# A change to a kernel

A Trainium2 kernel in raw Bass. Each change is traced through the code before it is run; then its result is given, and at the end why.

## The inputs

From the reference program:

~~~python
D_MODEL = 1024
BATCH = 1
SEQ = 512
DEPTH = 1
DEC_BATCH = 8
DEC_SEQ = 16
PAST_LEN = 1024
CHUNK = 64
GM_CHUNK = 128
GM_HEADS = 8
GM_HEAD_DIM = 128
GM_WIDTH = GM_HEADS * GM_HEAD_DIM
SSD_HEADS = 16
SSD_HEAD_DIM = 64
SSD_WIDTH = SSD_HEADS * SSD_HEAD_DIM
SSD_GROUPS = 2
SSD_STATE = 128
CONV_W = 4
CONV_DIM = SSD_WIDTH + 2 * SSD_GROUPS * SSD_STATE
D_MIX = GM_WIDTH + SSD_WIDTH
D_IN_PROJ = 2 * GM_WIDTH + SSD_WIDTH + CONV_DIM + SSD_HEADS
D_FF = 2816
N_MOD = 9
EPS = 1e-6
kernel_name = "hymba_gmlp_ssd_macaron_adaln_stream"
_drawn_inputs = setup_inputs
def setup_inputs(seed: int = 0) -> dict:
    key = jax.random.key(seed)
    ks = jax.random.split(key, 25)
    f32 = jnp.float32
    def nrm(k, shape, s):
        return jax.random.normal(k, shape, f32) * s
    dt0 = jnp.exp(jax.random.uniform(ks[17], (DEPTH, SSD_HEADS), f32, math.log(1e-3), math.log(1e-1)))
    return {
        "x_prompt": nrm(ks[0], (BATCH, SEQ, D_MODEL), 1.0),
        "x_sample": nrm(ks[1], (DEC_BATCH, DEC_SEQ, D_MODEL), 1.0),
        "state_ssm": nrm(ks[2], (DEPTH, DEC_BATCH, SSD_HEADS, SSD_HEAD_DIM, SSD_STATE), 0.1),
        "state_conv": nrm(ks[3], (DEPTH, DEC_BATCH, CONV_W - 1, CONV_DIM), 0.5),
        "c_prompt": nrm(ks[4], (BATCH, D_MODEL), 1.0),
        "c_sample": nrm(ks[5], (DEC_BATCH, D_MODEL), 1.0),
        "w_ada": nrm(ks[6], (DEPTH, D_MODEL, N_MOD * D_MODEL), 0.5 * D_MODEL ** -0.5),
        "b_ada": nrm(ks[7], (DEPTH, N_MOD * D_MODEL), 0.02),
        "norm_g": 1.0 + nrm(ks[8], (DEPTH, 3, D_MODEL), 0.02),
        "ffn_w1": nrm(ks[9], (DEPTH, 2, D_MODEL, 2 * D_FF), D_MODEL ** -0.5),
        "ffn_w2": nrm(ks[10], (DEPTH, 2, D_FF, D_MODEL), D_FF ** -0.5),
        "w_in": nrm(ks[11], (DEPTH, D_MODEL, D_IN_PROJ), D_MODEL ** -0.5),
        "gm_norm_g": 1.0 + nrm(ks[12], (DEPTH, GM_WIDTH), 0.02),
        "gm_ws": nrm(ks[13], (DEPTH, GM_HEADS, GM_CHUNK, GM_CHUNK), GM_CHUNK ** -0.5),
        "gm_b": 1.0 + nrm(ks[14], (DEPTH, GM_HEADS, GM_CHUNK), 0.02),
        "conv_w": nrm(ks[15], (DEPTH, CONV_W, CONV_DIM), CONV_W ** -0.5),
        "conv_b": nrm(ks[16], (DEPTH, CONV_DIM), 0.02),
        "dt_bias": dt0 + jnp.log(-jnp.expm1(-dt0)),
        "a_log": jnp.log(jax.random.uniform(ks[18], (DEPTH, SSD_HEADS), f32, 1.0, 16.0)),
        "d_skip": 1.0 + nrm(ks[19], (DEPTH, SSD_HEADS), 0.1),
        "ssd_norm_g": 1.0 + nrm(ks[20], (DEPTH, SSD_WIDTH), 0.02),
        "w_out": nrm(ks[21], (DEPTH, D_MIX, D_MODEL), D_MIX ** -0.5),
        "final_norm_g": 1.0 + nrm(ks[22], (D_MODEL,), 0.02),
        "w_ada_final": nrm(ks[23], (D_MODEL, 2 * D_MODEL), 0.5 * D_MODEL ** -0.5),
        "b_ada_final": nrm(ks[24], (2 * D_MODEL,), 0.02),
    }
def setup_inputs(seed=0):
    import zlib
    import numpy as np
    out = dict(_drawn_inputs(seed))
    spreads = {}
    factors = {'gm_norm_g': 8.398,
     'gm_b': 46.035,
     'd_skip': 5.295,
     'ssd_norm_g': 32.939,
     'final_norm_g': 2.875,
     'b_ada_final': 2.833}
    for name, (base, spread) in spreads.items():
        noise = np.random.default_rng([zlib.crc32(name.encode()), seed]).standard_normal(out[name].shape)
        drawn = base * np.exp(spread * noise) if base else spread * noise
        out[name] = __import__('jax').numpy.asarray(drawn.astype(out[name].dtype))
    for name, factor in factors.items():
        out[name] = (out[name] * factor).astype(out[name].dtype)
    return out
~~~

## The kernel

This version passes the check below. Parts that the changes do not touch are left out, as marked.

~~~python
from contextlib import ExitStack
import concourse.bass as bass
from concourse import mybir
F32 = mybir.dt.float32
F32R = mybir.dt.float32r
ACT = mybir.ActivationFunctionType
ALU = mybir.AluOpType
AX = mybir.AxisListType
P = 128
D_MODEL = 1024
SEQ = 512
DEC_BATCH = 8
# ... lines 13 to 17 left out
ST = TT - 1
KD = D_MODEL // P
NSTR = 1 + DEC_BATCH
GRP = TOK // DEC_SEQ
D_FF = 2816
FF_TILES = D_FF // P
PARTS = (4, 4, 4, 4, 3, 3)
PART0 = (0, 4, 8, 12, 16, 19)
PLAIN = 3
KQ = KD // 2
WB = KQ * P
SLOTS = 7
HEADS = 16
# ... lines 31 to 33 left out
QUAD = 32
# ... lines 35 to 68 left out
ADA_MAIN = N_MOD * D_MODEL // ADA_COLS
# ... lines 70 to 72 left out
def trunk_program(nc, x_prompt, x_sample, state_ssm, state_conv, c_prompt, c_sample, w_ada, b_ada, norm_g,
# ... lines 74 to 81 left out
    def sem(name):
        return top.enter_context(nc.semaphore(name))
# ... lines 84 to 87 left out
    raw = [sb("raw0", [P, 4 * WB], stack=wbuf)]
# ... lines 89 to 100 left out
    after = sb("after", [P, 2, P])
# ... lines 102 to 108 left out
    xadd = sb("xadd", [P, TOK])
# ... lines 110 to 113 left out
    c_f32 = sb("c_f32", [P, KD, QUAD])
    quadsum = sb("quadsum", [P, QUAD])
    vecs = sb("vecs", [P, 3, HEADS])
# ... lines 117 to 140 left out
    s1w = sb("s1w", [P, WB], stack=reg)
    s2w = sb("s2w", [P, WB], stack=reg)
# ... lines 143 to 196 left out
    sb("below_y", [P, 2 * KQ * TOK], stack=reg)
# ... lines 198 to 203 left out
    U_Z = U_X + CT
    U_V = U_Z + KD
    U_OG = U_V + 2 * KD
# ... lines 207 to 218 stand in the diff
    s_in, g_in = ada_in[0:2], ada_in[2:4]
    d_mm, d_row, d_tr, d_sum = sem("d_mm"), sem("d_row"), sem("d_tr"), sem("d_sum")
    ch_mm, ch_row, ch_tr, ch_sum = (
        sem("ch_mm"), sem("ch_row"), sem("ch_tr"), sem("ch_sum"))
    mod_ready = sem("mod_ready")
    w_in_sb = [sem(f"w_in_sb{i}") for i in range(2)]
# ... lines 225 to 231 stand in the diff
    acc_free = [sem(f"acc_free{i}") for i in range(2)]
    x_ready = sem("x_ready")
    hhi_ready, hid_ready = sem("hhi_ready"), sem("hid_ready")
# ... lines 235 to 279 left out
    def kxn(w, k, n):
        return w[:, 0:k * n].rearrange("p (k n) -> p k n", n=n)
# ... lines 282 to 286 left out
    def half_of(ap, h):
        return ap[:, h * HALF:(h + 1) * HALF]
# ... lines 289 to 321 left out
    def hn_f(f):
        kk, odd = f % KQ, f // KQ
# ... lines 324 to 332 left out
    def t34_f(kk):
        return (xadd, rT)[kk % 2]
# ... lines 335 to 349 left out
    w1 = ffn_w1[0].rearrange("a (k p) n -> a p k n", p=P)
# ... lines 351 to 359 left out
    N_PAIR = FF_TILES
    PART_OF = [part for part, kh in enumerate(PARTS) for _ in range(kh)]
    BLK_PAIR, BLK_DOWN, JOB_PAIR, JOB_DOWN, JOB_END = [], [], [], [], []
    for part, kh in enumerate(PARTS):
        for _ in range(kh):
            BLK_PAIR.append(JOB_END[-1] if JOB_END else 0)
            JOB_PAIR.append(len(JOB_END))
            JOB_END.append(BLK_PAIR[-1] + (4 if len(BLK_PAIR) <= PLAIN else SLOTS))
        BLK_DOWN.append(JOB_END[-1])
        JOB_DOWN.append(len(JOB_END))
        JOB_END += [BLK_DOWN[-1] + KQ, BLK_DOWN[-1] + KD]
    NB, JOBS = JOB_END[-1], len(JOB_END)
    SLOT0, RAW0 = (2, 4), (0, 1)
    BLOCK = {}
    for p, b in enumerate(BLK_PAIR):
        for j in range(4 if p < PLAIN else SLOTS):
            BLOCK[b + j] = ("plain" if p < PLAIN else "wino", p, j)
    for part, b in enumerate(BLK_DOWN):
        for d in range(KD):
            BLOCK[b + d] = ("down", part, d)
    DUO_ROWS = ({1: 0, 2: 1, 5: 2, 7: 3, 9: 4, 11: 5, 13: 6, 15: 7, 16: 8, 18: 9, 19: 10, 21: 11}, {3: 16, 7: 17})
    def job_of(b):
        kind, p, j = BLOCK[b]
        return JOB_PAIR[p] if kind != "down" else JOB_DOWN[p] + j // KQ
    def raw_of(fi, r):
        return (r + RAW0[fi]) % 2
    def raw_count(fi, r):
        n = 0
# ... lines 388 to 397 stand in the diff
        if kind == "down":
            c = j % KQ
# ... lines 400 to 413 stand in the diff
        return fi == 1 and PARTS[part] == KQ - 1
    LOWS_BESIDE = ((0,), (), (), (1,), (2,), (3,), (4,), (5, 6, 7))
    def down_halves(fi, part, d):
# ... lines 417 to 465 left out
    def wait(eng, s, v):
        if not isinstance(v, int) or v > 0:
            eng.wait_ge(s, v)
    block = top.enter_context(nc.Block())
    @block.sync
    def _(sp):
        def first_col(col):
            return col if isinstance(col, int) else sp.snap(col)
        def load_unit(n, i, rows, col):
            col = first_col(col)
            wait(sp, wlo_done, n - 1 + i * 2)
            if isinstance(i, int) and n < 2:
                sp.wait_ge(blk_lo, JOB_END[JOBS - 2])
            k = KD
            sp.dma_start(kxn(wraw[n % 2], k, P), rows[:, :, bass.ds(col, P)]).then_inc(w_in_sb[n % 2], 16)
        def load_duo(duo, js=range(2)):
            m = ADA_FIRST + 2 * duo
            src, c = (wada, m) if m < ADA_MAIN else (wadaf, m - ADA_MAIN)
            if duo == DUO_GAP[0] + 1:
                sp.wait_ge(blk_done, BLK_DOWN[-1])
            elif not lane_of(duo):
                wait(sp, d_mm, duo)
            for j in js:
                sp.dma_start(kxn(duo_raw(duo, j), KD, ADA_COLS),
                             src[:, :, (c + j) * ADA_COLS:(c + j + 1) * ADA_COLS]).then_inc(duo_in(duo, j)[0], 16)
        def load_job(fi, r):
            w = raw[raw_of(fi, r)]
            done = raw_in[raw_of(fi, r)]
            if r >= 2:
                sp.wait_ge(blk_lo, fi * NB + JOB_END[r - 2])
            if r in JOB_PAIR:
                p = JOB_PAIR.index(r)
# ... lines 498 to 503 stand in the diff
            sp.dma_start(kxn(w, kh, WB), w2[fi, :, h0:h0 + kh, c:c + WB]).then_inc(done, 16)
        def load_ffn(fi, r0, duos):
            for r in range(r0, JOBS):
# ... lines 507 to 509 left out
        def load_two(n, src, col):
            def two(i):
                for d in range(2):
                    load_unit(n + d, i, src, i * (2 * P) + (col + d * P))
            return two
        def load_first(s):
# ... lines 516 to 521 left out
            sp.dma_start(kxn(ada_raw[r], KD, ADA_COLS),
                         wada[:, :, m * ADA_COLS:(m + 1) * ADA_COLS]).then_inc(ada_in[r], 16)
        sp.dma_start(c_row[0:1, :], c_prompt).then_inc(c_in, 16)
        sp.dma_start(c_row[1:NSTR, :], c_sample).then_inc(c_in, 16)
        for c in range(TT):
            src = x_prompt[0, c * P:(c + 1) * P, :] if c < ST else x_sample.rearrange("b t d -> (b t) d")
            sp.dma_start(x_row[c][:, :], src).then_inc(x_in[c], 16)
# ... lines 529 to 534 left out
        sp.wait_ge(c_tr, 1)
# ... lines 536 to 543 left out
        sp.wait_ge(blk_lo, NB)
# ... lines 545 to 571 left out
        sp.dma_start(gm_g[:, :], gm_norm_g[0].partition_broadcast(P)).then_inc(mix_in, 16)
        sp.dma_start(gm_bias[:, :], gm_b[0].rearrange("h t -> (h t)").partition_broadcast(P)).then_inc(mix_in, 16)
# ... lines 574 to 598 left out
    def _(pool):
# ... lines 600 to 604 left out
        st.done(nc.gpsimd.affine_select(out=ident[:, :], in_=ident[:, :], pattern=[[-1, P]],
                                        compare_op=ALU.not_equal, fill=1.0, base=0, channel_multiplier=1))
# ... lines 607 to 621 left out
        def norm_samples(m, used0, shift, scale):
# ... lines 623 to 633 left out
            for j in range(KD):
# ... lines 635 to 642 left out
                per_stream = [modc[:, q + f, 1:NSTR].unsqueeze(2).broadcast_to([P, DEC_BATCH, DEC_SEQ])
                              for q in (scale, shift)]
                if m == 0:
                    pool.wait_ge(mod_ready, j // 2 + 1)
                    st.done(nc.gpsimd.tensor_tensor(out=tv, in0=tv, in1=per_stream[0], op=ALU.mult))
                    nc.gpsimd.tensor_tensor(out=tv, in0=tv, in1=per_stream[1], op=ALU.add).then_inc(tms_ready, 1)
                    continue
                if m == 3 and j:
                    pool.wait_ge(prod_ready, 2 * KD + j + 1)
                    st.done(nc.gpsimd.tensor_tensor(out=tv, in0=tv, in1=per_stream[0], op=ALU.mult))
                    nc.gpsimd.tensor_tensor(out=tv, in0=tv, in1=per_stream[1], op=ALU.add).then_inc(tms_ready, 1)
# ... lines 654 to 658 left out
                st.done(nc.gpsimd.tensor_tensor(out=t, in0=t, in1=rT[:, SEQ:TOK], op=ALU.mult))
                to = tv
                if m == 1:
                    to = by_stream(tmp[f % 2][:, SEQ:TOK])
# ... lines 663 to 669 stand in the diff
        pool.wait_ge(st_tr, 3)
        for i in range(2):
            nc.gpsimd.memset(xpad[i][:, 0:CONV_W - 1], 0.0).then_inc(pad0_ready, 1)
# ... lines 673 to 682 left out
        def v_store(i):
            pool.wait_ge(vn_ready, i + 1)
            pool.dma_start(gm_v_sample[0].rearrange("b t d -> (b t) d")[:, bass.ds(i * P, P)],
                           xadd[:, ST * P:TT * P]).then_inc(v_out, 16)
# ... lines 687 to 692 stand in the diff
                              ).then_inc(tms_ready, 1)
        def z_samples(f):
            pool.wait_ge(x_ready, 2 * KD + f + 1)
            wait(pool, z_tr, f - 1)
            nc.gpsimd.tensor_tensor(out=by_stream(tmp[f % 2][:, SEQ:TOK]),
                                    in0=by_stream(xT[:, f * TOK + SEQ:(f + 1) * TOK]),
                                    in1=modc[:, 10 * KD + f, 1:NSTR].unsqueeze(2).broadcast_to(
# ... lines 700 to 703 left out
    def _(pe):
        mm = nc.tensor.matmul
        def unit(n, i, hi, lo, k_ready, ks=None):
            p, kt = n % 2, KD
            wh, wl = (kxn(weights(n, i, t, kt * P), kt, P) for t in range(2))
# ... lines 709 to 781 left out
        def to_tokens(out, src, used, v):
            wait(pe, used, v)
            for c in range(TT):
                last = nc.tensor.transpose(out[:, c * P:(c + 1) * P], src[:, c * P:(c + 1) * P], ident[:, :])
            return last
        pe.wait_ge(pool_step, 2)
        pe.wait_ge(c_silu, 1)
        for k in range(KD):
            last = mm(pB[:, k * NSTR:(k + 1) * NSTR], c_sil[0:NSTR, k * P:(k + 1) * P], ident[0:NSTR, 0:NSTR],
                      start=True, stop=True)
        last.then_inc(c_tr, 1)
# ... lines 793 to 800 left out
        pe.wait_ge(setup_in, 16 * 7)
        mm(pB[:, BANK:BANK + MODT], b_row[0:MODT, :], ident[0:MODT, 0:MODT], start=True, stop=True)
        mm(pB[:, BANK + P:BANK + P + N_PAR], p_row[0:N_PAR, :], ident[0:N_PAR, 0:N_PAR],
# ... lines 804 to 810 stand in the diff
                pe.wait_ge(*duo_in(duo, j))
            if duo == 0:
                pe.wait_ge(ch_sum, ADA_FIRST)
            elif not lane_of(duo):
                pe.wait_ge(d_row, duo)
            for kk in range(KQ):
                for j in range(2):
                    for kh in range(2):
                        k, q = kh * KQ + kk, 2 * j + kh
                        last = mm(q_rows[lane_of(duo)][q * QUAD:(q + 1) * QUAD, :], c_f32[:, k, :],
                                  kxn(duo_raw(duo, j), KD, ADA_COLS)[:, k, :], start=(kk == 0), stop=(kk == KQ - 1))
# ... lines 822 to 831 left out
        def cond_rows(bank, raw):
            for k in range(KD):
                q = k % (P // QUAD)
                last = mm(ch_rows[bank][q * QUAD:(q + 1) * QUAD, :], c_f32[:, k, :], kxn(raw, KD, ADA_COLS)[:, k, :],
# ... lines 836 to 853 left out
        def plain_first(fi):
# ... lines 855 to 857 left out
            for j, k in enumerate(order):
                odd, kk = divmod(k, KQ)
# ... lines 860 to 866 left out
                for d, lo, a in ((0, 0, hn_hi), (0, 1, hn_hi), (1, 0, hn_hi), (0, 0, hn_lo), (1, 0, hn_lo), (1, 1, hn_hi)):
# ... lines 868 to 870 left out
                    if a is hn_hi and kk == 0:
                        pe.wait_ge(blk_lo if lo else blk_hi, g + b + 1)
                    ends = (d, lo, a) in ((0, 0, hn_lo), (1, 1, hn_hi))
                    w = slot_of(fi, b, lo, WB)[:, kk * P:(kk + 1) * P]
                    for h in range(2):
                        last = mm(half(acc[d], h), w, a[:, k * TOK + h * HALF:k * TOK + (h + 1) * HALF],
                                  start=(j == 0 and a is hn_hi and lo == 0), stop=(j == KD - 1 and ends))
                        if j == KD - 1 and ends:
                            last.then_inc(blk_done, 1)
        def plain_pair(fi, p):
            b = BLK_PAIR[p]
            for d in range(2):
                for odd in range(2):
                    j = 2 * d + odd
                    pe.wait_ge(blk_lo, fi * NB + b + j + 1)
                    if odd == 0:
                        pe.wait_ge(silu_done if d == 0 else hidp_done, fi * N_PAIR + p)
# ... lines 888 to 895 left out
                    last.then_inc(blk_done, 1)
        def product(fi, b, out, block, first):
            pe.wait_ge(blk_lo, fi * NB + b + 1)
# ... lines 899 to 904 left out
            last.then_inc(blk_done, 1)
        def wino_pair(fi, p, cols):
            b, n, x = BLK_PAIR[p], wino_before(fi, p), x_bank[p % 2]
            pe.wait_ge(silu_done, fi * N_PAIR + p - 1)
# ... lines 909 to 911 left out
            if p == PLAIN:
                pe.wait_ge(silu_done, fi * N_PAIR + p)
                pe.wait_ge(t_ready, 6 * fi + KQ)
# ... lines 915 to 926 left out
            if p == PLAIN:
                pe.wait_ge(t_ready, 6 * fi + KQ + 2)
# ... lines 929 to 932 left out
        def first_downs(fi, part):
            b, kt, third = fi * NB + BLK_DOWN[part], PARTS[part], third_beside(fi, part)
            other = kt - 1 if kt == KQ - 1 else kt - 2
            pe.wait_ge(hid_ready, fi * N_PAIR + PART0[part] + kt - 1)
            for stretch in range(2):
                for d in range(3 if third else 2):
# ... lines 939 to 943 left out
                    if 0 in ks:
                        pe.wait_ge(blk_lo, b + d + 1)
                        if d == 0:
                            wait(pe, down_used, (fi * len(PARTS) + part) * KD)
                        elif d == 1:
                            pe.wait_ge(c_sum, 3 * (wino_before(fi, PART0[part] + kt - 1) + 1))
                    elif d == 0:
                        pe.wait_ge(hid_ready, fi * N_PAIR + PART0[part] + kt)
# ... lines 952 to 959 left out
                    if kt - 1 in ks:
                        last.then_inc(blk_done, 1)
# ... lines 962 to 973 left out
        def shift_row(kind, fs=range(KD)):
            pe.wait_ge(down_used, 2 * len(PARTS) * KD - 1 + kind)
# ... lines 976 to 979 left out
        def down(fi, part, d):
            b, kt, a = BLK_DOWN[part] + d, PARTS[part], down_halves(fi, part, d)
            before = (fi * len(PARTS) + part) * KD
            pe.wait_ge(blk_lo, fi * NB + b + 1)
            if d == 1:
                pe.wait_ge(c_sum, 3 * (wino_before(fi, PART0[part] + kt - 1) + 1))
# ... lines 986 to 995 left out
            for j, (k, t, h) in enumerate(ks):
                if j in turned:
                    z_tile(turned[j])
                if d == 0 and t == 0 and h == 0 and k in (0, kt - 1):
                    pe.wait_ge(hid_ready, fi * N_PAIR + PART0[part] + (kt if k else kt - 1))
# ... lines 1001 to 1005 left out
            last.then_inc(blk_done, 1)
# ... lines 1007 to 1050 left out
        def conv_tr_tile(p, i, j, src=None):
            pe.wait_ge(xcv_ready, i * 2 + (j + 1))
            to_tokens(pB, tmp[p] if src is None else src, conv_tr_used, i * 2 + j).then_inc(conv_tr, 1)
# ... lines 1054 to 1294 left out
    def _(act):
        st = Steps(act, act_step)
        A = nc.scalar.activation
        def hi(n, i=0):
# ... lines 1299 to 1302 left out
            if isinstance(i, int) and n < 2:
                act.wait_ge(blk_done, NB - 3 + n)
            if not isinstance(i, int) or n + 2 * i not in (U_X + 2, U_OG + 2):
                wait(act, unit_done, i * 2 + (n - 1))
            A(weights(n, i, 0, w), wraw[p][:, 0:w], ACT.Copy).then_inc(whi_done, 1)
        def done(n, i=0):
            act.wait_ge(unit_done, i * 2 + (n + 1))
        def blk(fi, b):
            if b >= NB:
# ... lines 1312 to 1318 stand in the diff
                act.wait_ge(blk_done, fi * NB + b - SLOTS + 1)
# ... lines 1320 to 1325 stand in the diff
              ).then_inc(rms_sqrt, 1)
        def copy_r(m):
            src = pC if m else acc[0]
            act.wait_ge(r_tr, 2 * m + 1)
            A(rT[:, SEQ:TOK], src[:, SEQ:TOK], ACT.Copy).then_inc(rs_ready, 1)
            act.wait_ge(r_tr, 2 * m + 2)
            A(rT[:, 0:SEQ], src[:, 0:SEQ], ACT.Copy).then_inc(rinv_ready, 1)
        def sqrt_table():
            A(warm[:, :], eps_t[:, :], ACT.Sqrt)
        def z_prompt(f):
            wait(act, z_tr, f - 1)
            A(tmp[f % 2][:, 0:SEQ], xT[:, f * TOK:f * TOK + SEQ], ACT.Copy, scale=modc[:, 10 * KD + f, 0:1]
              ).then_inc(prod_ready, 1)
        def z_row(f):
            act.wait_ge(z_tr, f + 1)
            A(y_row[:, :, f * P:(f + 1) * P], z_bank_of(f)[:, 0:TOK].rearrange("p (c n) -> p c n", c=TT), ACT.Copy
              ).then_inc(z_rowed, 1)
        def last_square(m, ready):
            act.wait_ge(xhalf_ready, LAST_SQUARE[m] + 1)
            A(half_of(sq, 0), half_of(tile(xT, KD - 1), 0), ACT.Square).then_inc(sqhalf_ready, 1)
            act.wait_ge(x_ready, ready)
            A(half_of(sq, 1), half_of(tile(xT, KD - 1), 1), ACT.Square).then_inc(sq_ready, 1)
# ... lines 1348 to 1356 left out
        def shifted(fi, order, j, shift):
# ... lines 1358 to 1361 left out
            A(t, t, ACT.Identity, bias=modc[:, k, 0:1], scale=modc[:, KD + k, 0:1]).then_inc(hnf_ready, 1)
        def high(fi, order, j):
            act.wait_ge(hnf_ready, fi * KD + j + 1)
            act.wait_ge(tms_ready, tms0[0] + j + 1)
            A(tile(hn_hi, order[j]), hn_f(order[j]), ACT.Copy).then_inc(nhi_ready, 1)
        def norm_first():
            def row(s):
                act.wait_ge(ch_mm, s + 1)
                wait(act, ch_tr, s - 1)
                A(ada_row[s % 2][:, :], ch_rows[s % 2], ACT.Copy).then_inc(ch_row, 1)
# ... lines 1372 to 1395 left out
        def norm_ffn(shift):
            order = [j // 2 + KQ * (j % 2) for j in range(KD)]
# ... lines 1398 to 1406 left out
        act.wait_ge(c_in, 32)
        A(c_sil[:, :], c_row[:, :], ACT.Silu).then_inc(c_silu, 1)
        act.dma_start(b_row[0:N_MOD * KD, :], b_ada[0].rearrange("(r c) -> r c", c=P)).then_inc(setup_in, 16)
        act.dma_start(b_row[N_MOD * KD:MODT, :], b_ada_final.rearrange("(r c) -> r c", c=P)).then_inc(setup_in, 16)
        for r, src in ((R_NORM, norm_g[0].rearrange("a (r c) -> (a r) c", c=P)),
                       (R_FINAL, final_norm_g.rearrange("(r c) -> r c", c=P)),
                       (R_SSDN, ssd_norm_g[0].rearrange("(r c) -> r c", c=P)),
                       (R_CW, conv_w[0].rearrange("a (r c) -> (a r) c", c=P)),
# ... lines 1415 to 1426 stand in the diff
            act.wait_ge(tok_sq, c + 1)
            if c == 1:
                copy_c()
        act.wait_ge(masks_done, 1)
        A(rcol[:, :], rcol[:, :], ACT.Sqrt, bias=eps_t[:, 0:1], scale=1.0 / D_MODEL).then_inc(rms_sqrt, 1)
        copy_r(0)
        def duo_row(duo):
# ... lines 1434 to 1437 left out
            A(srow[:, lane * ADA_COLS:(lane + 1) * ADA_COLS], q_rows[lane], ACT.Copy).then_inc(d_row, 1)
        def t_high(fi, kk):
            act.wait_ge(t_sum, 3 * (KQ * fi + kk + 1))
            A(t_part(0, kk, 0, 1), t2_f(kk), ACT.Copy)
            A(t_part(0, kk, 1, 3), t34_f(kk)[:, :], ACT.Copy).then_inc(thi_ready, 1)
        def t1_high(fi):
            act.wait_ge(blk_done, fi * NB + BLK_PAIR[PLAIN])
            for q in range(2):
                A(hn_hi[:, 2 * q * TOK:2 * (q + 1) * TOK].rearrange("p (k x) -> p k x", k=2)[:, :, HALF:TOK],
                  t1_two(q), ACT.Copy).then_inc(thi_ready, 1)
        def hid_high(fi, p):
            act.wait_ge(hidp_done, fi * N_PAIR + p + 1)
            A(tile(hid_hi, p - PART0[PART_OF[p]]), hidp[:, :], ACT.Copy).then_inc(hhi_ready, 1)
        def plain_pair(fi, p):
            b = BLK_PAIR[p]
            if p == 1:
                t_high(fi, 1)
            act.wait_ge(blk_done, fi * NB + b + 2)
# ... lines 1456 to 1464 left out
            act.wait_ge(blk_done, fi * NB + b + 4)
# ... lines 1466 to 1470 left out
        def wino_pair(fi, p):
            b, n = BLK_PAIR[p], wino_before(fi, p)
            x = x_bank[p % 2]
            def snapshot(name, bank, done):
                act.wait_ge(blk_done, fi * NB + b + done)
                A(snaps[name], bank, ACT.Copy).then_inc(snap, 1)
# ... lines 1477 to 1480 left out
            snapshot("s1", x, 3)
# ... lines 1482 to 1488 left out
            act.wait_ge(blk_done, fi * NB + b + 7)
# ... lines 1490 to 1492 left out
        def ffn(fi, squares):
            last_part = len(PARTS) - 1
            for part, kh in enumerate(PARTS):
                for p in range(PART0[part], PART0[part] + kh):
                    if p < PLAIN:
                        plain_pair(fi, p)
                    else:
                        wino_pair(fi, p)
# ... lines 1501 to 1507 stand in the diff
                for d in range(KD):
                    blk(fi, BLK_DOWN[part] + d + 7)
                    if part < last_part:
# ... lines 1511 to 1540 left out
        A(stT[:, :, :], pB[:, BANK:BANK + CT * 24].rearrange("p (j r) -> p j r", r=24), ACT.Copy).then_inc(st_done, 1)
        done(U_X)
        A(split2(sq[0:2 * QUAD, :]), halves(pC)[0:2 * QUAD], ACT.Copy).then_inc(dt_rowed, 1)
# ... lines 1544 to 1548 left out
        def xbc_in(n, i, j):
# ... lines 1550 to 1555 left out
            A(by_stream(xpad[b][:, PAD_P:PAD], PAD_S)[:, :, 3:PAD_S],
              by_stream(acc[p][:, BANK + SEQ - HALF:BANK + HALF]), ACT.Copy).then_inc(acc_free[p], 1)
# ... lines 1558 to 1568 left out
        def conv_out(i, j):
# ... lines 1570 to 1574 left out
            A(dst, pB[:, 0:TOK].rearrange("p (c n) -> p c n", c=TT), ACT.Copy).then_inc(conv_tr_used, 1)
# ... lines 1576 to 1596 left out
        A(dt_zr[:, :], dt_a[:, :], ACT.Copy).then_inc(dta_hi, 1)
# ... lines 1598 to 1608 left out
        A(tail_row[:, 2 * BANK:CONV_DIM], pC[0:TAIL, 0:CONV_DIM - 2 * BANK], ACT.Copy).then_inc(tail_done, 1)
# ... lines 1610 to 1618 left out
        def make_bblk(g):
            act.wait_ge(*((seg_done, TT * SSD_G) if g else (st_mm, ST * SSD_G)))
            for b in range(DEC_BATCH):
                last = A(bblk[g][:, b * NSTATE:(b + 1) * NSTATE], btm[:, ST, g * P:(g + 1) * P], ACT.Copy,
                         scale=stream_of[:, b:b + 1])
            last.then_inc(bblk_ready, 1)
        def state_copy(j):
            act.wait_ge(h0_tr, j + 1)
            wait(act, ys_mm, j - 1)
            A(h0Ts[j % 2].rearrange("p a b n -> p a (b n)"),
              acc_h0[:, :].rearrange("p (a x) -> p a x", a=SSD_G), ACT.Copy).then_inc(h0T_ready, 1)
# ... lines 1630 to 1650 left out
        for q in range(2):
            A(hout[q], pC[:, q * BANK:(q + 1) * BANK], ACT.Copy).then_inc(hout_ready, 1)
# ... lines 1653 to 1662 left out
        def v_stats(h):
# ... lines 1664 to 1666 left out
            A(stat[:, 3, :], stat[:, 2, :], ACT.Sqrt, bias=eps_t[:, 0:1], scale=1.0 / P).then_inc(vstd_ready, 1)
        def gm_hi_part(h):
            act.wait_ge(gmp_ready, h + 1)
            A(tile(gm_hi, h), gmp[:, :], ACT.Copy).then_inc(gmhi_ready, 1)
# ... lines 1671 to 1705 left out
        for f in range(KD):
            act.wait_ge(yp_ready, f + 1)
            A(tile(hn_hi, f), tmp[f % 2][:, :], ACT.Copy).then_inc(yhi_ready, 1)
# ... lines 1709 to 1737 left out
    def _(dve):
        V = nc.vector
        st = Steps(dve, dve_step)
        def lo(n, i=0):
# ... lines 1742 to 1745 left out
            V.tensor_tensor(out=weights(n, i, 1, w), in0=wraw[p][:, 0:w], in1=weights(n, i, 0, w).bitcast(F32),
                            op=ALU.subtract).then_inc(wlo_done, 1)
        def done(n, i=0):
            dve.wait_ge(unit_done, i * 2 + (n + 1))
        def add_gated(n, i, f, q, count_x):
# ... lines 1751 to 1757 left out
            ins = V.tensor_tensor(out=x, in0=x, in1=gated[:, :], op=ALU.add)
# ... lines 1759 to 1762 left out
        def gated_prompt(x, a, q, f, s, e):
            p = s % HALF
            return V.scalar_tensor_tensor(out=x[:, s:e], in0=a[s // HALF][:, p:p + e - s], scalar=gate[:, q, f * GRP:f * GRP + 1],
                                          in1=x[:, s:e], op0=ALU.mult, op1=ALU.add)
        def gated_samples(a, q, f):
            g = gate[:, q, (f + 1) * GRP - DEC_BATCH:(f + 1) * GRP].unsqueeze(2).broadcast_to([P, DEC_BATCH, DEC_SEQ])
            V.tensor_tensor(out=by_stream(xadd[:, SEQ:TOK]), in0=by_stream(a[1][:, SEQ - HALF:HALF]), in1=g,
                            op=ALU.mult)
        def add_samples(x):
            return V.tensor_tensor(out=x[:, SEQ:TOK], in0=x[:, SEQ:TOK], in1=xadd[:, SEQ:TOK], op=ALU.add)
        def add_gated_by_halves(m, a, q, finished, used, after_first_half):
# ... lines 1774 to 1776 left out
            after_first_half()
            dve.wait_ge(*finished)
            gated_samples(a, q, KD - 1)
# ... lines 1780 to 1823 stand in the diff
        def r_of(m):
            dve.wait_ge(rms_sqrt, m + 1)
            V.reciprocal(out=rcol[:, :], in_=rcol[:, :]).then_inc(rcol_ready, 1)
# ... lines 1827 to 1829 left out
        def low(j, f):
            dve.wait_ge(nhi_ready, nhi0[0] + j + 1)
            V.tensor_tensor(out=tile(hn_lo, f), in0=hn_f(f), in1=tile(hn_hi, f).bitcast(F32), op=ALU.subtract
                            ).then_inc(hn_ready, 1)
        def norm_first():
            dve.wait_ge(rinv_ready, 1)
            for f in FIRST_TILE[0:KQ]:
# ... lines 1837 to 1844 left out
            for f in FIRST_TILE[KQ:KD]:
# ... lines 1846 to 1882 left out
        V.tensor_reduce(out=quadsum[:, :], in_=ident[:, :].rearrange("p (q c) -> p c q", c=QUAD),
                        axis=AX.X, op=ALU.add).then_inc(quads_done, 1)
# ... lines 1885 to 1891 left out
        V.tensor_copy(par[:, :], pB[:, BANK + P:BANK + P + N_PAR]).then_inc(quads_done, 1)
        dve.wait_ge(quads_done, 2)
        def duo_sum(duo):
# ... lines 1895 to 1899 left out
            st.done(V.tensor_tensor(out=out, in0=part[:, 0], in1=bias.broadcast_to([P, 2, 2, NSTR]), op=ALU.add))
            V.tensor_tensor(out=out, in0=part[:, 1], in1=out, op=ALU.add).then_inc(d_sum, 1)
        def first_scale(q):
            for s in (2 * q, 2 * q + 1):
                dve.wait_ge(ch_tr, s + 1)
                m = 2 * FIRST_CHUNK[s]
                V.tensor_tensor(out=modc[:, m:m + 2, :], in0=ch_cols[s % 2].rearrange("p (f c) -> p f c", c=NSTR),
                                in1=b_col[:, m:m + 2].unsqueeze(2).broadcast_to([P, 2, NSTR]), op=ALU.add
                                ).then_inc(ch_sum, 1)
            dve.wait_ge(ch_sum, 2 * q + 2)
            g = par[:, R_NORM + m - KD:R_NORM + m - KD + 2].unsqueeze(2).broadcast_to([P, 2, NSTR])
            v = modc[:, m:m + 2, :]
            V.scalar_tensor_tensor(out=v, in0=v, scalar=1.0, in1=g, op0=ALU.add, op1=ALU.mult).then_inc(mod_ready, 1)
            dve.wait_ge(mod_ready, q + 1)
        def norm_scale(row, scale):
            g = par[:, row:row + KD].unsqueeze(2).broadcast_to([P, KD, NSTR])
            v = modc[:, scale:scale + KD, :]
            return V.scalar_tensor_tensor(out=v, in0=v, scalar=1.0, in1=g, op0=ALU.add, op1=ALU.mult)
        def spread_gate(q, factor):
# ... lines 1919 to 1922 left out
                            scalar1=factor, scalar2=None, op0=ALU.mult)
            st.done(V.tensor_scalar(out=g[:, :, GRP - DEC_BATCH:GRP], in0=v[:, :, 1:NSTR],
                                    scalar1=factor, scalar2=None, op0=ALU.mult))
# ... lines 1926 to 1932 stand in the diff
            V.tensor_tensor(out=half_of(t34_f(kk), 1), in0=half_of(b, 0), in1=t2_f(kk), op=ALU.subtract
                            ).then_inc(t_sum, 1)
        def t_low(fi, kk):
            dve.wait_ge(thi_ready, 6 * fi + kk + 1)
            V.tensor_tensor(out=t_part(1, kk, 0, 1), in0=t2_f(kk), in1=t_part(0, kk, 0, 1).bitcast(F32),
                            op=ALU.subtract)
            V.tensor_tensor(out=t_part(1, kk, 1, 3), in0=t34_f(kk)[:, :], in1=t_part(0, kk, 1, 3).bitcast(F32),
                            op=ALU.subtract).then_inc(t_ready, 1)
        def t1_low(fi):
            for q in range(2):
                dve.wait_ge(thi_ready, 6 * fi + KQ + q + 1)
                dst, high = (t[:, 2 * q * TOK:2 * (q + 1) * TOK].rearrange("p (k x) -> p k x", k=2)[:, :, HALF:TOK]
                             for t in (hn_lo, hn_hi))
                V.tensor_tensor(out=dst, in0=t1_two(q), in1=high.bitcast(F32), op=ALU.subtract).then_inc(t_ready, 1)
        def hid_low(fi, p):
            dve.wait_ge(hhi_ready, fi * N_PAIR + p + 1)
            i = p - PART0[PART_OF[p]]
            V.tensor_tensor(out=tile(hid_lo, i), in0=hidp[:, :], in1=tile(hid_hi, i).bitcast(F32), op=ALU.subtract
                            ).then_inc(hid_ready, 1)
        def plain_pair(fi, p, cols):
            b = BLK_PAIR[p]
# ... lines 1954 to 1964 left out
            dve.wait_ge(blk_done, fi * NB + b + 4)
            dve.wait_ge(silu_done, fi * N_PAIR + p + 1)
# ... lines 1967 to 1970 left out
            if p < PLAIN - 1:
# ... lines 1972 to 1979 left out
        def wino_pair(fi, p, cols):
            b, n = BLK_PAIR[p], wino_before(fi, p)
# ... lines 1982 to 1986 left out
            dve.wait_ge(blk_done, fi * NB + b + 4)
            dve.wait_ge(snap, 4 * n + 3)
            dve.wait_ge(hid_ready, fi * N_PAIR + p)
            V.tensor_tensor(out=c21, in0=snaps["s1"], in1=z_bank, op=ALU.add).then_inc(c_sum, 1)
            blk(fi, b + 10)
            dve.wait_ge(snap, 4 * n + 4)
            V.tensor_tensor(out=c22, in0=snaps["s2"], in1=snaps["p7"], op=ALU.add).then_inc(c_sum, 1)
            blk(fi, b + 11)
            dve.wait_ge(blk_done, fi * NB + b + 6)
# ... lines 1996 to 2002 stand in the diff
            blk(fi, b + 13)
            hid_low(fi, p)
        def down(fi, part, d, q, between):
            b, last = fi * NB + BLK_DOWN[part] + d, part == len(PARTS) - 1
# ... lines 2007 to 2010 left out
            if last and d == KD - 1:
                add_gated_by_halves((1, 4)[fi], a, q, (blk_done, b + 1), used, between)
                return
            dve.wait_ge(blk_done, b + 1)
# ... lines 2015 to 2024 left out
        def ffn(fi, q, sq0):
            cols = None
            for part, kh in enumerate(PARTS):
                for p in range(PART0[part], PART0[part] + kh):
                    if p < PLAIN:
# ... lines 2030 to 2081 left out
        V.tensor_tensor(out=dtw[:, :, QUAD:2 * QUAD], in0=dtw_raw[:, :, :],
                        in1=dtw[:, :, 0:QUAD].bitcast(F32), op=ALU.subtract).then_inc(dtw_ready, 1)
# ... lines 2084 to 2124 left out
        for j in range(XT_, CT):
            if j == DT_AT:
                dve.wait_ge(dt_tr, 1)
                V.tensor_tensor(out=by_tile(dt_z),
                                in0=pC[:, 0:TT * QUAD].rearrange("p (c h) -> p c h", h=QUAD)[:, :, 16:32],
                                in1=per_head[0], op=ALU.add).then_inc(dt_z_ready, 1)
# ... lines 2131 to 2172 left out
        def add_within(s):
            c, g, h0, x = parts(s)
            dve.wait_ge(y_mm, s + 1)
            V.tensor_tensor(out=x, in0=yt2, in1=y_bank[int(s > ST * SSD_G)][:, 0:BANK], op=ALU.add).then_inc(y_done, 1)
# ... lines 2177 to 2180 left out
        V.tensor_tensor(out=dt_er[:, :], in0=dt_a[:, :], in1=dt_z, op=ALU.subtract).then_inc(dta_lo, 1)
# ... lines 2182 to 2184 left out
        for a, b, src in ((0, n_p, pB[:, :]), (n_p, TT * SSD_G, pC[:, BANK:BANK + SSD_G * P])):
# ... lines 2186 to 2189 left out
        for s in range(ST * SSD_G):
# ... lines 2191 to 2210 left out
            if c:
                V.tensor_tensor(out=hs, in0=hs, in1=pC[:, BANK:2 * BANK], op=ALU.add).then_inc(hst_ready, 1)
# ... lines 2213 to 2278 left out
        for kind, src in enumerate((pB, pC)):
# ... lines 2280 to 2416 left out
~~~

## The check

Each version is built for the chip and then run in the instruction-level simulator with its race detector on. The run must end, and the outputs must be finite and agree with the reference within bounds. A version can fail by a data race, a semaphore race, a deadlock, NaN or inf, wrong values, a read of memory that it has not written, or a refusal by the build. The simulator fills memory that was never written with NaN and refuses most reads of bytes that still belong to an earlier tile.

## Change 1, to the kernel above

~~~diff
--- before.py
+++ after.py
@@ -207,12 +207,11 @@
     U_OY = U_OG + KD
     U_END = U_OY + KD
     c_in, setup_in, tok_sq = sem("c_in"), sem("setup_in"), sem("tok_sq")
-    vecs_in = sem("vecs_in")
     x_in = [sem(f"x_in{i}") for i in range(TT)]
     masks_done = sem("masks_done")
     pool_step, act_step, dve_step = sem("pool_step"), sem("act_step"), sem("dve_step")
     c_silu = sem("c_silu")
-    c_tr, c_used, quads_done = sem("c_tr"), sem("c_used"), sem("quads_done")
+    c_tr, quads_done = sem("c_tr"), sem("quads_done")
     par_tr = sem("par_tr")
     xt_tr, xt_done = sem("xt_tr"), sem("xt_done")
     ada_in = [sem(f"ada_in{i}") for i in range(len(ada_raw))]
@@ -225,7 +224,8 @@
     whi_done, wlo_done = sem("whi_done"), sem("wlo_done")
     unit_done = sem("unit_done")
     raw_in = [sem(f"raw_in{i}") for i in range(2)]
-    blk_hi, blk_lo, blk_done, s_sum = sem("blk_hi"), sem("blk_lo"), sem("blk_done"), sem("s_sum")
+    blk_hi, blk_lo, blk_done = sem("blk_hi"), sem("blk_lo"), sem("blk_done")
+    s12_sum, s34_sum, neg_ready = sem("s12_sum"), sem("s34_sum"), sem("neg_ready")
     snap, c_sum, silu_done, hidp_done, down_used = (
         sem("snap"), sem("c_sum"), sem("silu_done"), sem("hidp_done"), sem("down_used"))
     hnf_ready, t_sum, thi_ready, t_ready = sem("hnf_ready"), sem("t_sum"), sem("thi_ready"), sem("t_ready")
@@ -388,10 +388,12 @@
         for s in range(fi + 1):
             for q in range(JOBS if s < fi else r + 1):
                 if raw_of(s, q) == raw_of(fi, r):
-                    n += 16 if q in JOB_DOWN or q - 1 in JOB_DOWN else 32
+                    n += 16 if q in JOB_DOWN or q - 1 in JOB_DOWN else 32 + 16 * int(q in JOB_PAIR[PLAIN:])
         return n
     def slot_of(fi, b, lo, cols):
         return slots[(b + SLOT0[fi]) % SLOTS][:, lo * WB:lo * WB + cols]
+    def s1_of(p):
+        return xadd[:, 0:WB] if (p - PLAIN) % 2 else s1w[:, :]
     def source_of(fi, b):
         kind, p, j = BLOCK[b]
         w = raw[raw_of(fi, job_of(b))]
@@ -400,14 +402,14 @@
             return w[:, 0:PARTS[p] * WB].rearrange("p (k n) -> p k n", n=WB)[:, :, c * P:(c + 1) * P]
         if kind == "plain":
             return w[:, j * WB:(j + 1) * WB]
-        return (w[:, 0:WB], w[:, 2 * WB:3 * WB], s2w[:, :], w[:, 3 * WB:4 * WB], s1w[:, :], w[:, WB:2 * WB],
+        return (w[:, 0:WB], w[:, 2 * WB:3 * WB], s2w[:, :], w[:, 3 * WB:4 * WB], s1_of(p), w[:, WB:2 * WB],
                 w[:, 0:WB])[j]
     def slot_as(fi, b, lo):
         kind, p, j = BLOCK[b]
         if kind != "down":
             return slot_of(fi, b, lo, WB)
         return slot_of(fi, b, lo, PARTS[p] * P).rearrange("p (k n) -> p k n", n=P)
-    S_AT = {1: 2, 2: 3, 4: 1, 6: 4}
+    S_AT = {1: (s34_sum, 16), 2: (s12_sum, 32), 4: (s12_sum, 16), 6: (s34_sum, 32)}
     def wino_before(fi, p):
         return fi * (N_PAIR - PLAIN) + p - PLAIN
     def third_beside(fi, part):
@@ -498,6 +500,9 @@
                 for d in range(2):
                     sp.dma_start(kxn(w[:, 2 * d * WB:2 * (d + 1) * WB], KD, P),
                                  w1[fi][:, :, d * D_FF + p * P:d * D_FF + (p + 1) * P]).then_inc(done, 16)
+                if p >= PLAIN:
+                    sp.dma_start(kxn(s1_of(p), KQ, P), w1[fi][:, 0:KQ, D_FF + p * P:D_FF + (p + 1) * P]
+                                 ).then_inc(done, 16)
                 return
             part = next(q for q, first in enumerate(JOB_DOWN) if r - first in (0, 1))
             h0, kh, c = PART0[part], PARTS[part], (r - JOB_DOWN[part]) * WB
@@ -663,7 +668,22 @@
                     if f >= 2:
                         used0(f - 2)
                 nc.gpsimd.tensor_tensor(out=to, in0=tv, in1=per_stream[1], op=ALU.add).then_inc(tms_ready, 1)
+        def weight_sums(fi):
+            for p in range(PLAIN, N_PAIR):
+                n, r = wino_before(fi, p), JOB_PAIR[p]
+                w, s1 = raw[raw_of(fi, r)], s1_of(p)
+                pool.wait_ge(raw_in[raw_of(fi, r)], raw_count(fi, r))
+                pool.dma_start(s1, w[:, 3 * WB:4 * WB], accum_op=ALU.add).then_inc(s12_sum, 16)
+                pool.wait_ge(neg_ready, 2 * n + 1)
+                wait(pool, s34_sum, 32 * n)
+                pool.dma_start(w[:, 2 * WB:3 * WB], s2w[:, :], accum_op=ALU.add).then_inc(s34_sum, 16)
+                pool.wait_ge(s12_sum, 32 * n + 16)
+                pool.wait_ge(s34_sum, 32 * n + 16)
+                pool.dma_start(s2w[:, :], s1, accum_op=ALU.add).then_inc(s12_sum, 16)
+                pool.wait_ge(neg_ready, 2 * n + 2)
+                pool.dma_start(w[:, 0:WB], w[:, WB:2 * WB], accum_op=ALU.add).then_inc(s34_sum, 16)
         norm_samples(0, None, 0, KD)
+        weight_sums(0)
         pool.wait_ge(blk_done, BLK_DOWN[-1])
         pool.dma_start(st_row, state_conv[0].rearrange("b k c -> (b k) c")).then_inc(st_in, 16)
         norm_samples(1, lambda f: pool.wait_ge(hn_ready, KD + f + 1), 3 * KD, 4 * KD)
@@ -687,6 +707,7 @@
         repeat(pool, None, 0, 0, KD, v_store)
         pool.wait_ge(v_out, 16 * KD)
         norm_samples(3, None, 6 * KD, 7 * KD)
+        weight_sums(1)
         pool.wait_ge(mod_ready, 6)
         nc.gpsimd.tensor_copy(sh_wide.rearrange("p (f b t) -> p f b t", f=KD, b=DEC_BATCH),
                               modc[:, 9 * KD:10 * KD, 1:NSTR].unsqueeze(3).broadcast_to([P, KD, DEC_BATCH, DEC_SEQ])
@@ -804,7 +825,7 @@
            start=True, stop=True).then_inc(par_tr, 1)
         pe.wait_ge(xt_done, TT)
         spread_r(0)
-        pe.wait_ge(c_used, 1)
+        pe.wait_ge(c_silu, 2)
         pe.wait_ge(quads_done, 2)
         def duo_rows(duo):
             for j in range(2):
@@ -1312,7 +1333,7 @@
                 return
             kind, p, j = BLOCK[b]
             if kind == "wino" and j in S_AT:
-                act.wait_ge(s_sum, 4 * wino_before(fi, p) + S_AT[j])
+                act.wait_ge(S_AT[j][0], 32 * wino_before(fi, p) + S_AT[j][1])
             else:
                 act.wait_ge(raw_in[raw_of(fi, job_of(b))], raw_count(fi, job_of(b)))
             if b >= SLOTS:
@@ -1320,6 +1341,15 @@
             elif fi:
                 act.wait_ge(unit_done, U_OY if b < 3 else U_END)
             A(slot_as(fi, b, 0), source_of(fi, b), ACT.Copy).then_inc(blk_hi, 1)
+            if kind == "wino" and j == 2:
+                act.wait_ge(blk_lo, fi * NB + b - 1)
+                A(raw[raw_of(fi, job_of(b))][:, 0:WB], s2w[:, :], ACT.Copy, scale=-1.0).then_inc(neg_ready, 1)
+            if b + 2 < NB and BLOCK[b + 2][0] == "wino" and BLOCK[b + 2][2] == 0:
+                r = job_of(b + 2)
+                act.wait_ge(raw_in[raw_of(fi, r)], raw_count(fi, r))
+                if BLOCK[b + 2][1] > PLAIN:
+                    act.wait_ge(blk_lo, fi * NB + BLK_PAIR[BLOCK[b + 2][1] - 1] + 3)
+                A(s2w[:, :], raw[raw_of(fi, r)][:, 0:WB], ACT.Copy, scale=-1.0).then_inc(neg_ready, 1)
         def rms_root(m):
             act.wait_ge(rms_mm, m)
             A(rcol[:, :], pC[:, 0:TOK].rearrange("p (c x) -> p c x", x=P)[:, :, 0], ACT.Sqrt, bias=eps_t[:, 0:1]
@@ -1415,12 +1445,12 @@
                        (R_CB, conv_b[0].rearrange("(r c) -> r c", c=P))):
             act.dma_start(p_row[r:r + src.shape[0], :], src).then_inc(setup_in, 16)
         for q, src in enumerate((dt_bias, a_log, d_skip)):
-            act.dma_start(vecs[:, q, :], src[0].partition_broadcast(P)).then_inc(vecs_in, 16)
+            act.dma_start(vecs[:, q, :], src[0].partition_broadcast(P)).then_inc(setup_in, 16)
         def copy_c():
             act.wait_ge(masks_done, 1)
             act.wait_ge(c_tr, 1)
             c_cols = pB[:, 0:KD * NSTR].rearrange("p (k c) -> p k c", c=NSTR)
-            A(c_f32[:, :, 0:NSTR], c_cols, ACT.Copy).then_inc(c_used, 1)
+            A(c_f32[:, :, 0:NSTR], c_cols, ACT.Copy).then_inc(c_silu, 1)
         for c in range(TT):
             act.wait_ge(x_in[c], 16)
             A(hn_lo[:, 0:D_MODEL], x_row[c][:, :], ACT.Square, accum_out=rcol[:, c:c + 1]).then_inc(tok_sq, 1)
@@ -1501,7 +1531,7 @@
                     if p in DUO_ROWS[fi]:
                         duo_row(DUO_ROWS[fi][p])
                 if part == last_part and fi == 0:
-                    act.wait_ge(vecs_in, 48)
+                    act.wait_ge(setup_in, 16 * (7 + 3))
                     st.done(A(vecs[:, 1, :], vecs[:, 1, :], ACT.Exp))
                 if part == last_part:
                     sqrt_table()
@@ -1780,44 +1810,12 @@
             gated_prompt(x, a, q, KD - 1, HALF, SEQ).then_inc(used[0], 1)
             dve.wait_ge(*used)
             add_samples(x).then_inc(x_ready, 1)
-        def s_add(out, in0, in1, op):
-            V.tensor_tensor(out=out, in0=in0, in1=in1, op=op).then_inc(s_sum, 1)
-        def first_sums(fi, b):
-            if b not in BLOCK or BLOCK[b][0] != "wino" or BLOCK[b][2] or (fi, b) in summed:
-                return
-            summed.add((fi, b))
-            w = raw[raw_of(fi, job_of(b))]
-            a11, a21, a22 = w[:, 0:WB], w[:, 2 * WB:3 * WB], w[:, 3 * WB:4 * WB]
-            dve.wait_ge(raw_in[raw_of(fi, job_of(b))], raw_count(fi, job_of(b)))
-            n = wino_before(fi, BLOCK[b][1])
-            if n:
-                dve.wait_ge(blk_lo, last_low[4])
-            s_add(s1w[:, :], a21, a22, ALU.add)
-            dve.wait_ge(s_sum, 4 * n + 1)
-            s_add(a21, a11, a21, ALU.subtract)
-        summed, last_low = set(), {}
         def blk(fi, b):
             if b >= NB:
                 return
-            kind, p, j = BLOCK[b]
-            w = raw[raw_of(fi, job_of(b))]
-            if kind == "wino":
-                n = wino_before(fi, p)
-                first_sums(fi, b)
-                if j == 1:
-                    if n:
-                        dve.wait_ge(blk_lo, last_low[2])
-                    dve.wait_ge(s_sum, 4 * n + 2)
-                    s_add(s2w[:, :], s1w[:, :], w[:, 0:WB], ALU.subtract)
-                if j == 3:
-                    dve.wait_ge(s_sum, 4 * n + 3)
-                    dve.wait_ge(blk_lo, fi * NB + b - 2)
-                    s_add(w[:, 0:WB], w[:, WB:2 * WB], s2w[:, :], ALU.subtract)
             dve.wait_ge(blk_hi, fi * NB + b + 1)
             V.tensor_tensor(out=slot_as(fi, b, 1), in0=source_of(fi, b), in1=slot_as(fi, b, 0).bitcast(F32),
                             op=ALU.subtract).then_inc(blk_lo, 1)
-            if kind == "wino":
-                last_low[j] = fi * NB + b + 1
         def add_square(k, square=sq):
             dve.wait_ge(sq_ready, k + 1)
             V.tensor_tensor(out=ssum[:, :], in0=ssum[:, :], in1=square[:, :], op=ALU.add).then_inc(sq_added, 1)
@@ -1926,7 +1924,7 @@
         def t_sums(fi, kk):
             a, b, n = hn_f(kk), hn_f(kk + KQ), 3 * (KQ * fi + kk)
             V.tensor_tensor(out=t1_f(kk), in0=half_of(a, 1), in1=half_of(a, 0), op=ALU.subtract).then_inc(t_sum, 1)
-            V.tensor_tensor(out=half_of(t34_f(kk), 0), in0=half_of(b, 1), in1=half_of(a, 1), op=ALU.subtract)
+            V.tensor_tensor(out=half_of(t34_f(kk), 0), in0=half_of(a, 1), in1=half_of(b, 1), op=ALU.subtract)
             dve.wait_ge(t_sum, n + 1)
             V.tensor_tensor(out=t2_f(kk), in0=half_of(b, 1), in1=t1_f(kk), op=ALU.subtract).then_inc(t_sum, 1)
             dve.wait_ge(t_sum, n + 2)
@@ -1996,7 +1994,6 @@
             dve.wait_ge(hidp_done, fi * N_PAIR + p)
             V.tensor_tensor(out=c11, in0=snaps["s0"], in1=w_bank, op=ALU.add).then_inc(c_sum, 1)
             blk(fi, b + 12)
-            first_sums(fi, b + 14)
             dve.wait_ge(silu_done, fi * N_PAIR + p + 1)
             dve.wait_ge(c_sum, 3 * n + 2)
             V.tensor_tensor(out=hidp[:, :], in0=silg[:, :], in1=hidp[:, :], op=ALU.mult).then_inc(hidp_done, 1)
~~~

### Trace

1. Hunks in order.
   - Semaphores: `vecs_in`, `c_used` and `s_sum` go; `s12_sum`, `s34_sum` and `neg_ready` come.
   - `raw_count`: 48 for a wino pair job. `s1_of(p)`: `s1w` or `xadd[:, 0:WB]`. `source_of` j=4 and `S_AT` follow.
   - `load_job`: a third DMA loads a21 into `s1_of(p)`.
   - Pool: `weight_sums(fi)`, four accumulating DMAs per wino pair, called twice.
   - PE: `c_used` 1 becomes `c_silu` 2.
   - ACT `blk`: new waits and two negated copies, into `raw[..][:, 0:WB]` and `s2w`.
   - ACT setup: the three `vecs` DMAs increment `setup_in`; `copy_c` increments `c_silu`; the Exp wait becomes `16 * (7 + 3)`.
   - DVE: `s_add`, `first_sums` and their waits go; `t_sums` swaps the operands of its first t34 half.

2. Semaphore number: three removed, three added, so the total is unchanged. No SBUF tensor is added.

3. `raw_count`. A plain pair has two DMAs, 32. A wino pair has those two plus the `s1_of` load, 48. A down job has one, 16. `JOB_PAIR[PLAIN:]` is exactly the jobs with `p >= PLAIN`. Each load with r >= 2 waits `blk_lo` at `JOB_END[r - 2]`, so the earlier load on the same `raw_in` was consumed first. The counts agree.

4. Algebra. s1 starts as a21 and gains a22: S1 = a21 + a22. `s2w` = -a11, then a21 += s2w gives a21 - a11, the negative of the old a11 - a21. `s2w` += s1 gives S1 - a11, the old S2. `w[:, 0:WB]` becomes -S2, then gains a12: a12 - S2, as before. The negated third factor is multiplied by the t34 half 0, which is now a1 - b1 instead of b1 - a1. The signs cancel provided that half belongs to block 1; the product lines are left out, and the paired change of sign is consistent with it.

5. Does `s12_sum` mix increments of two pairs? For n=0 the first DMA takes it to 16, Pool waits 16, the second takes it to 32. The next pair's first s12 DMA is issued after `pool.wait_ge(neg_ready, 2 * n + 2)`. That increment is made by ACT after block j=2, whose own wait was `s12_sum` at 32n+32. So 32 is complete before 48 starts. `s34_sum`: the second DMA is behind the wait for 32n+16, the next pair's first behind `wait(pool, s34_sum, 32 * n)`. The last pair of fi=0 is n=18; fi=1 starts at n=19, with thresholds 608. Both counters are ordered.

6. `s2w` lifetime. The next pair's first negated copy is queued in `blk` at the block two before the pair; for p > PLAIN it waits `blk_lo` at the previous pair's count 3, so DVE's read of j=2 is done, and ACT's own reads came earlier behind `blk_lo`-linked work. Pool's read of `s2w` into a21 ended before `s34_sum` 32n+16, which Pool waits before `s2w += s1`. The overwrite of a11 with -S2 waits `blk_lo` at `fi * NB + b - 1` with b = pair+2, which is block 0's low part. Block 6 waits `s34_sum` 32n+32. These edges hold.

7. `s1_of` lifetime. p=3 is job 3 and uses `s1w`; p=4 is job 6 and uses `xadd`; p=5 is job 7; p=6 is job 8. Job 6 waits `JOB_END[4]`, past the plain pairs' t34 work in `xadd`, which PLAIN pairs consumed. Job 8 waits `JOB_END[6]`, all of p=4's low blocks, including j=4. `gated_samples` writes `xadd[:, SEQ:TOK]`, columns 512 to 639, while s1 covers 0 to 511. No overlap.

8. Can ACT stall? For p=4 after part 0's downs, the copy is called at down block 6. Its `raw_in` for job 6 needs `JOB_END[4]`, down blocks 0 to 3, already converted by ACT and then DVE. For consecutive pairs the call is at block 5 of the previous pair, and needs only its first three low blocks. No cycle appears in the printed waits. Accumulating DMAs are issued from GpSimd, which the Trainium skill's DMA page gives as the engine for accumulate, and each same-bytes predecessor is waited for as that page demands.

9. `c_silu`. Increment 1 is the Silu, increment 2 is `copy_c`, both ACT instructions on a strict FIFO. `copy_c` also waits `c_tr`, which PE raises after its wait for `c_silu` 1. Value 2 can only mean the copy. Closed.

10. `setup_in`. The DMAs on it are two for `b_row` and five for `p_row` (`R_NORM`, `R_FINAL`, `R_SSDN`, `R_CW`, `R_CB`): seven, total 112. PE has `pe.wait_ge(setup_in, 16 * 7)` and then reads `b_row` and `p_row` by matmul. Now ACT issues directly after them, with no printed wait on the first seven, three `vecs` DMAs with `.then_inc(setup_in, 16)`. Ten transfers are in flight together, total 160.

11. Does 112 still mean that the seven rows landed? A possible meeting: six of the first seven complete (96) plus one `vecs` transfer (16) gives 112 with one `p_row` slice missing. Could the ACT queue make them complete in order? The Trainium skill's DMA page says completion is not FIFO per issuing engine, and that two DMAs in flight sharing one semaphore can fill each other's count; on HWDGE the sequencer even posts 16 - k at once for a transfer that uses few engines. Nothing orders the increments of the seven and the three. The previous code kept the three on `vecs_in`, waited at its full 48, and this problem did not exist.

12. Is there any other order? The later ACT wait, `16 * (7 + 3)`, is a full total and sound, but it is in the last part of the first FFN, far after PE's wait. Nothing between the seven and the three holds ACT: the loop over `(dt_bias, a_log, d_skip)` follows the `p_row` loop at once. The intermediate wait at 112 therefore stays ambiguous.

13. Weighing. The Winograd sums moved to Pool close through steps 3 to 8, and `c_silu` through step 9. The fault is the wait at 112 on a semaphore that ten unordered DMAs raise. It is at the start of the run and is a matter of ordering, so the race detector can report it whichever transfer lands first. The consequence would be a read of unlanded `p_row`, but the more direct report is that different increments can meet the wait. The forecast is a semaphore race on `setup_in`; the remaining doubt is whether the checker treats one issuing queue's increments as ordered.

Verdict before the run: it fails with a semaphore race (chance of passing: 17 in 100).

### Result

The version failed with a semaphore race.

~~~text
SemaphoreRace: PE (I-1200) waits for semaphore $101 setup_in >= 112, which can be met by Activation (I-11023) (incremented it to 16), Activation (I-11024) (incremented it to 32), Activation (I-11025) (incremented it to 48), Activation (I-11026) (incremented it to 64), Activation (I-11027) (incremented it to 80), Activation (I-11028) (incremented it to 96), Activation (I-11029) (incremented it to 112) and also by Activation (I-11026) (incremented it to 64), Activation (I-11027) (incremented it to 80), Activation (I-11028) (incremented it to 96), Activation (I-11029) (incremented it to 112), Activation (I-11030) (incremented it to 128), Activation (I-11031) (incremented it to 144), Activation (I-11032) (incremented it to 160): on hardware the wait may pass after either.
~~~

## Trying a fix

Steps 10 to 12 found it: I-11023 to I-11029 are the seven row loads, I-11030 to I-11032 the three `vecs` loads, and 112 is reachable from either mix. PE must wait for the full total, 160, on `setup_in`; this keeps the merge and needs no semaphore.

~~~diff
--- before.py
+++ after.py
@@ -820,5 +820,5 @@
             last.then_inc(xt_tr, 1)
         pe.wait_ge(masks_done, 1)
-        pe.wait_ge(setup_in, 16 * 7)
+        pe.wait_ge(setup_in, 16 * (7 + 3))
         mm(pB[:, BANK:BANK + MODT], b_row[0:MODT, :], ident[0:MODT, 0:MODT], start=True, stop=True)
         mm(pB[:, BANK + P:BANK + P + N_PAR], p_row[0:N_PAR, :], ident[0:N_PAR, 0:N_PAR],
~~~

All ten transfers are now counted before PE reads `b_row` and `p_row`, and no eleventh increment is printed, so no other set can reach 160. ACT issues all ten before `copy_c`, with no wait on PE among them, so no cycle arises. Space and semaphores stay as they are. The risk is a second fault in the moved Winograd sums, in the left-out use of `xadd`, `s1w` or `s2w`, or a left-out wait on `setup_in`. Chance of passing: 77 in 100.

The patched version failed with a data race.

~~~text
RaceCondition: Single-core race (core 0)
WRITE(s2w) without proper synchronization with prior op READ(s2w) which is Activation instruction #104, but this WRITE is only synchronized with Activation instructions through #103.
Prior Instruction I-11268 : ACT Activation wait:S[blk_lo]>=28 out=[dt.float32@raw0_set:[[2048, 128], [1, 512]]] in=[dt.float32@s2w_set:[[512, 128], [1, 512]], 0, -1, 0] func=ActivationFunctionType.Copy  update:S[neg_ready]++1
Current Instruction I-11280 : ACT Activation wait:S[blk_lo]>=30 out=[dt.float32@s2w_set:[[512, 128], [1, 512]]] in=[dt.float32@raw1_set:[[2048, 128], [1, 512]], 0, -1, 0] func=ActivationFunctionType.Copy  update:S[neg_ready]++1
~~~

### A second try, on top of the first

The run no longer reports `setup_in`; a fault that the first one hid now shows. I-11268 is ACT's copy of -S2 out of `s2w` for p=4: block 29 is its j=2, hence `blk_lo` 28. I-11280 is the next pair's copy of -a11 into `s2w`, queued at p=4's j=5 with `blk_lo` at `BLK_PAIR[4] + 3` = 30. Count 30 covers DVE's read and ACT's own copy for block 29, which is plausibly #103, but the copy of -S2 follows that, as #104. Its own increment is on `neg_ready`, which ACT never waits for, and step 6 of the trace missed this edge. Each pair raises `neg_ready` twice, so the next pair's write needs 2 * `wino_before` for that pair, here 4. The other copy's write over a11 is covered through Pool's wait at 2n + 1 and ACT's wait for `s12_sum`.

~~~diff
--- before.py
+++ after.py
@@ -1348,4 +1348,5 @@
                 r = job_of(b + 2)
                 act.wait_ge(raw_in[raw_of(fi, r)], raw_count(fi, r))
+                wait(act, neg_ready, 2 * wino_before(fi, BLOCK[b + 2][1]))
                 if BLOCK[b + 2][1] > PLAIN:
                     act.wait_ge(blk_lo, fi * NB + BLK_PAIR[BLOCK[b + 2][1] - 1] + 3)
~~~

ACT now starts each write of `s2w` after both negated copies of every earlier pair have completed, which orders the named write behind the named read. Those increments come from earlier ACT instructions, and later ones follow the wait, so neither a deadlock nor an ambiguous count arises. Pool's accesses to `s2w` are covered by ACT's waits on `s34_sum` and `s12_sum`. The remaining risk is another hidden race, most likely on `xadd` or the raw buffers beside left-out lines. Chance of passing: 75 in 100.

The patched version passed the check.

The run confirms that both reported faults are gone, the second by the `neg_ready` wait; the patched version was not run on a chip. The patch cures both. The wait at 160 gives up one overlap: PE's `b_row` and `p_row` matmuls now also wait for three `vecs` loads that they do not read. The moved sums stay. The `neg_ready` wait adds nothing needless between adjacent pairs; where down blocks lie between, block 6's wait already gives that order.

## Why change 1 failed

Two rules decide the case. The first is the one that step 11 names: completion is not FIFO per issuing engine, and DMAs in flight that share a semaphore can fill each other's count. Before the change, `vecs_in` kept the three `vecs` increments away from PE's wait. A chip would be harmed too: PE could transpose rows that have not landed (not run).

The second is that, off TensorE, an engine's queue order does not show that its earlier access has completed. The vector engine page of the Trainium skill measures this for consecutive DVE instructions in the read-after-write direction; for a write after a read on ACT, the checker's report is the source. A wait proves only what precedes the increment it counts, and `blk_lo` at the pair's count 3 needs nothing issued after that block's `blk_hi`. Before the change, ACT did not write `s2w`. DVE wrote it, behind `blk_lo` for the previous pair's j=2, and its own read of `s2w` in `s_add` was behind `s_sum`. Whether a chip would let this ACT write overtake the ACT read was not run.

The trace in hindsight. Steps 10 and 11 decided the first result: seven loads make 112, ten are in flight for 160, and nothing orders them. It settles step 13's doubt: one issuing queue's increments are not treated as ordered.

Step 6 is false where it says "These edges hold" for ACT's negated read of `s2w`, and so is step 13 where it says that the sums "close through steps 3 to 8". The next pair's `blk_lo` wait does not cover that read. Where the next pair follows directly, only ACT's queue order stood between the read and the next `s2w` write, and the second run reported exactly that. Where down blocks lie between, ACT's wait at block 6 for `s34_sum` 32n+32 already covers it. The patched version adds the missing `neg_ready` wait.

Step 4 rested partly on left-out product lines; the passing run bears out its signs.

To carry over. When DMAs are moved onto an existing semaphore, recheck every earlier wait on it: a wait below the new total is sound only if every increment that it does not count is ordered after the wait, or after the increments that it counts. When work moves onto another engine, recheck each buffer's reuse there, and see that some wait or explicit drain covers the last reader's completion, directly or through another engine's wait, even when reader and writer share an engine.
